# A change to a kernel

A Trainium2 kernel in raw Bass. Each change is traced through the code before it is run; then its result is given, and at the end why.

## The inputs

From the reference program:

~~~python
D_MODEL = 1024
BATCH = 1
SEQ = 128
DEPTH = 2
DEC_BATCH = 1
DEC_SEQ = 512
PAST_LEN = 128
GRID_W = 64
MLA_HEADS = 8
Q_LORA = 384
KV_LORA = 256
QK_NOPE = 64
QK_ROPE = 32
V_HEAD = 64
MLA_W = MLA_HEADS * V_HEAD
SOFTMAX_SCALE = (QK_NOPE + QK_ROPE) ** -0.5
ROPE_BASE = 10000.0
Q_BLOCK = 128
CONV_W = 256
CONV_K = 31
GMLP_W = 256
GMLP_GROUPS = 4
GMLP_CHUNK = 128
POOL_W = 256
POOL_WINDOWS = (2, 4, 8, 16)
POOL_GROUPS = 4
N_BRANCH = 4
D_FF = 2816
FFN_K = 3
NORM_EPS = 1e-6
OFF_KV = Q_LORA
OFF_CONV = OFF_KV + KV_LORA + QK_ROPE
OFF_GMLP = OFF_CONV + 2 * CONV_W
OFF_POOL = OFF_GMLP + 2 * GMLP_W
OFF_GATE = OFF_POOL + POOL_W
D_IN = OFF_GATE + N_BRANCH * D_MODEL
kernel_name = "hybrid_diffusion_parallel_mla_conv_gmlp_pool_step"
~~~

The reference program's inputs, by name, type and shape:

~~~text
x_prompt: float32 [1, 128, 1024]
x_sample: float32 [1, 512, 1024]
cache_ckv: float32 [1, 2, 128, 256]
cache_kpe: float32 [1, 2, 128, 32]
c: float32 [1, 1024]
c_ctx: float32 [1024]
ada_w: float32 [2, 1024, 6144]
ada_b: float32 [2, 6144]
pre_mix_g: float32 [2, 1024]
post_mix_g: float32 [2, 1024]
pre_ffn_g: float32 [2, 1024]
post_ffn_g: float32 [2, 1024]
w_in: float32 [2, 1024, 6048]
b_gate: float32 [2, 4096]
q_norm_g: float32 [2, 384]
w_q_b: float32 [2, 384, 768]
kv_norm_g: float32 [2, 256]
w_kv_b: float32 [2, 256, 1024]
w_o_mla: float32 [2, 512, 1024]
conv_dw: float32 [2, 31, 256]
conv_dw_b: float32 [2, 256]
conv_ln_g: float32 [2, 256]
conv_ln_b: float32 [2, 256]
w_conv_out: float32 [2, 256, 1024]
gmlp_ln_g: float32 [2, 256]
gmlp_ln_b: float32 [2, 256]
gmlp_ws: float32 [2, 4, 128, 128]
gmlp_bs: float32 [2, 4, 128]
w_gmlp_out: float32 [2, 256, 1024]
pool_w: float32 [2, 4, 64, 64]
pool_scale: float32 [2, 256]
w_pool_out: float32 [2, 256, 1024]
w_out: float32 [2, 1024, 1024]
ffn_up: float32 [2, 1024, 5632]
ffn_dw: float32 [2, 3, 5632]
ffn_dw_b: float32 [2, 5632]
ffn_down: float32 [2, 2816, 1024]
~~~

## The kernel

This version passes the check below. Parts that the changes do not touch are left out, as marked.

~~~python
from contextlib import ExitStack
import numpy as np
import concourse.bass as bass
from concourse import mybir
from concourse.alu_op_type import AluOpType as ALU
F32 = mybir.dt.float32
F32R = mybir.dt.float32r
I32 = mybir.dt.int32
ACT = mybir.ActivationFunctionType
AX = mybir.AxisListType
P = 128
DEPTH = 2
D_MODEL = 1024
DC = D_MODEL // P
SEQ, DEC_SEQ, PAST = 128, 512, 128
GRID_W = 64
HEADS, QK_NOPE, QK_ROPE, V_HEAD = 8, 64, 32, 64
QK = QK_NOPE + QK_ROPE
SOFTMAX_SCALE = QK ** -0.5
ROPE_BASE = 10000.0
Q_LORA, KV_LORA = 384, 256
QC, KVC = Q_LORA // P, KV_LORA // P
# ... lines 23 to 34 left out
SAMPLE0 = SEQ + 2
TOK = SAMPLE0 + DEC_SEQ + 2
HALF = TOK // 2
REGIONS = ((0, SEQ, 0), (SAMPLE0, DEC_SEQ, 1))
# ... lines 39 to 41 left out
NKEY = KEYS + SEQ
# ... lines 43 to 61 left out
ADA = 3 * DC
ADA_MIX, ADA_G = 2 * DC, DC
ADA_LOADS = 4
ADA_SLOTS, ADA_PARTS = 2, 3
# ... lines 66 to 68 left out
N_PAIRS = HEADS // 2
# ... lines 70 to 88 left out
SQ_HEAD, SQ_P1, SQ_OUT, SQ_GAP2, SQ_DOWN, SQ_LAYER = 0, 8, 13, 21, 29, 37
# ... lines 90 to 93 left out
PCOL, NPARAM = {}, 0
# ... lines 95 to 104 left out
def trunk_kernel(nc, x_in, cond_in, w_ada, w_lin, w_merge, w_pair, params_in, tables_in, ctx_ckv, ctx_kpe, const_in,
                 y_out, ckv_out, kpe_out):
    with ExitStack() as ctx:
# ... lines 108 to 121 left out
        ones = const[:, P:2 * P]
# ... lines 123 to 128 left out
        cond = sb("cond", 2 * DC, shape=[DC, 2])
# ... lines 130 to 141 left out
        def u(name, start, words, dt=F32, shape=None):
            assert start % 8 == 0 and start + words <= U_WORDS, (name, start + words, U_WORDS)
            return sb(name, words, dt, u0 + 4 * start, shape)
        yb = u("yb", 0, DC * TOK, shape=[DC, TOK])
        qa = u("qa", 0, QC * TOK, shape=[QC, TOK])
        ckv = u("ckv", 1936, KVC * NKEY, shape=[KVC, NKEY])
        v_pair = u("v_pair", 3472, NKEY, shape=[6, P])
        q_raw = u("q_raw", 4240, 2 * TOK, shape=[2, TOK])
        q_rot = u("q_rot", 5528, 2 * DEC_SEQ, shape=[2, DEC_SEQ])
        k_t = u("k_t", 6552, 2 * NKEY, shape=[2, NKEY])
        probs = u("probs", 8088, 2 * KEYS, shape=[2, KEYS])
        probs_t = u("probs_t", 9368, 5 * DEC_SEQ, shape=[5, DEC_SEQ])
        probs_tp = u("probs_tp", 11928, SEQ)
        diag_kv = u("diag_kv", 12056, NBLK * P, shape=[NBLK, P])
        kv_raw = u("kv_raw", 9368, KVC * TOK, shape=[KVC, TOK])
# ... lines 157 to 170 left out
        mg_hi = u("mg_hi", A_END, DC * TOK, F32R, shape=[DC, TOK])
        mg_lo = u("mg_lo", A_END + DC * TOK, DC * TOK, F32R, shape=[DC, TOK])
        E0 = A_END + 2 * DC * TOK
        sq = u("sq", E0, 2 * TOK, shape=[2, TOK])
# ... lines 175 to 180 stand in the diff
        gate_t = u("gate_t", E0, 4 * TOK, shape=[4, TOK])
        macc = u("macc", E0 + 4 * TOK, TOK)
        mtmp = u("mtmp", E0 + 3224, TOK)
        ws_t = u("ws_t", E0 + 3872, 4 * P)
        pw = u("pw", E0 + 4512, 10 * P)
# ... lines 186 to 190 left out
        ada_raw = u("ada_raw", E0 + 3872, ADA_SLOTS * D_MODEL, shape=[ADA_SLOTS, D_MODEL])
        ada_part = u("ada_part", E0 + 3872 + ADA_SLOTS * D_MODEL, ADA_PARTS * 2 * P, shape=[ADA_PARTS, 2, P])
        a_hi = u("a_hi", F0, 2 * TOK, F32R, shape=[2, TOK])
        a_lo = u("a_lo", F0 + 2 * TOK, 2 * TOK, F32R, shape=[2, TOK])
        ps = ctx.enter_context(nc.psum_tensor("ps", [P, 8, 512], F32))
        def pset(s):
            return ps[:, 2 * s:2 * s + 2, :]
        def halves(s, lo=0, hi=P):
            return ps[lo:hi, 2 * s:2 * s + 2, 0:HALF]
        def line(s, n, lo=0, hi=P):
            return pset(s).rearrange("p a b -> p (a b)")[lo:hi, 0:n]
        def region(s, g, lo=0, hi=P):
            return ps[lo:hi, 2 * s + g, 0:(SEQ, DEC_SEQ)[g]]
        def two(ap):
            return ap.rearrange("p (a b) -> p a b", a=2)
        def sem(name):
            return ctx.enter_context(nc.semaphore(name))
# ... lines 208 to 213 left out
        set_full = [sem(f"set_full{s}") for s in range(4)]
        set_empty = [sem(f"set_empty{s}") for s in range(4)]
        layer_free = sem("layer_free")
        par_loaded = sem("par_loaded")
# ... lines 218 to 223 stand in the diff
        conv1_done = sem("conv1_done")
        ctx_loaded = sem("ctx_loaded")
        pw_loaded = sem("pw_loaded")
        pw_used = sem("pw_used")
        halo_zero = sem("halo_zero")
        cond_tanh = sem("cond_tanh")
        cond_ready = sem("cond_ready")
# ... lines 231 to 250 left out
        q_part = sem("q_part")
# ... lines 252 to 274 left out
        def ring_round(L, phase, k):
            return L * RING_LAYER + (RING0[phase] + k)
        def set_use(L, phase, s, k):
# ... lines 278 to 283 stand in the diff
        @block.sync
        def _(sp):
            sp.dma_start(const[:, :], const_in).then_inc(const_in_place, 16)
            sp.dma_start(cond[:, :, :], cond_in).then_inc(const_in_place, 16)
# ... lines 288 to 295 left out
            with sp.Fori(0, DEPTH) as L:
# ... lines 297 to 301 left out
                sp.dma_start(ckv[:, :, DEC_SEQ:KEYS], ctx_ckv[bass.ds(L, 1)].rearrange("a p c n -> (a p) c n")).then_inc(ctx_loaded, 16)
                for hd in range(2):
                    sp.dma_start(k_t[QK_NOPE:QK, hd, DEC_SEQ:KEYS], ctx_kpe[bass.ds(L, 1)].rearrange("a p n -> (a p) n")).then_inc(ctx_loaded, 16)
                sp.dma_start(ws_t[:, :], tables_in[bass.ds(L, 1), :, 1024:1536].rearrange("a p n -> (a p) n")).then_inc(ws_loaded, 16)
                load_linear(L, "p1", 2, P1_BLOCKS // SLOTS - 2)
                for p in range(N_PAIRS):
                    sp.wait_ge(pw_used, L * N_PAIRS + (p + 1))
                    sp.dma_start(pw[:, :], w_pair[bass.ds(L * N_PAIRS + p, 1)].rearrange("a p n -> (a p) n")).then_inc(pw_loaded, 16)
                with sp.Fori(0, DC) as d:
                    at = 0
                    for b, n in enumerate(MERGE_SIZES):
# ... lines 313 to 325 left out
        def _(pool):
# ... lines 327 to 368 left out
        def _(pe):
            def begin(L, phase, s, k):
                pe.wait_ge(set_empty[s], set_use(L, phase, s, k + 1))
            def product(L, phase, r, s, blocks, rhs, k_wait=None):
                total = sum(n for _, _, n in blocks)
                k = 0
                for b, (slot, nth, n) in enumerate(blocks):
                    pe.wait_ge(w_split[slot], ring_round(L, phase, nth + 1) + r)
# ... lines 377 to 386 left out
                    last.then_inc(set_full[s] if b == len(blocks) - 1 else w_used[slot], 1)
            def h_part(k):
                return h_hi[:, k, :], h_lo[:, k, :]
            def first_group(L, phase, rhs, k_wait):
                for k in range(DC):
# ... lines 392 to 394 left out
                    for s in range(4):
# ... lines 396 to 400 left out
                        if k == DC - 1:
                            last.then_inc(set_full[s], 1)
                    if k < DC - 1:
                        last.then_inc(w_used[k % SLOTS], 1)
            def ada(n, part, s, at=0):
                pe.wait_ge(ada_summed, n)
                for g in range(2):
                    pe.matmul(ps[:, 2 * s, HALF + at + g:HALF + at + g + 1], ada_part[:, part, g, :], ones[:, 0:1], start=True, stop=True)
            def two_blocks(j):
                return [((2 * j) % SLOTS, 2 * j // SLOTS, TILES), ((2 * j + 1) % SLOTS, (2 * j + 1) // SLOTS, TILES)]
            def sum_over_partitions(L, phase, s, k, n, src=sq_sum):
                begin(L, phase, s, k)
                pe.wait_ge(sum_ready, n)
                for b in range(NBLK):
                    last = pe.matmul(ps[:, 2 * s, b:b + 1], src[:, BLOCK_COL[b]:BLOCK_COL[b] + P], ones[:, 0:1],
                                     start=True, stop=True)
                last.then_inc(set_full[s], 1)
            def spread(L, phase, s, k, n, src=diag):
                begin(L, phase, s, k)
                pe.wait_ge(diag_ready, n)
                pe.matmul(ps[:, 2 * s, 0:P], ones, src[:, 0, :], start=True, stop=True)
                pe.matmul(ps[:, 2 * s + 1, :], ones, src[:, 1:NBLK, :].rearrange("p a b -> p (a b)"),
                          start=True, stop=True).then_inc(set_full[s], 1)
# ... lines 424 to 426 left out
            def x_rms(L, phase, k, n_diag, sq0):
                begin(L, phase, 3, 0)
                pe.matmul(ps[:, 6, 0:NBLK], ident, zeros, start=True, stop=False)
                for c in range(DC):
                    pe.wait_ge(sq_ready, L * SQ_LAYER + (sq0 + c + 1))
                    for b in range(NBLK):
                        last = pe.matmul(ps[:, 6, b:b + 1], sq[:, c % 2, BLOCK_COL[b]:BLOCK_COL[b] + P], ones[:, 0:1],
                                         start=False, stop=(c == DC - 1 and b == NBLK - 1))
                    last.then_inc(sq_used if c < DC - 1 else set_full[3], 1)
                spread(L, phase, 1, k, n_diag + 1)
            pe.wait_ge(const_in_place, 32)
            pe.wait_ge(cond_ready, 1)
# ... lines 439 to 448 stand in the diff
                uses = [0, 0, 0, 0]
                def p1_tile(t):
                    s = P1_SET[t]
# ... lines 452 to 473 left out
                for b in range(NBLK):
                    s, bank = (0, b // 2) if b < 4 else (1, 0)
# ... lines 476 to 478 left out
                    for c in range(2):
                        last = pe.transpose(ps[:, 2 * s + bank, (b % 2) * 256 + c * P:(b % 2) * 256 + (c + 1) * P],
                                            br[:, c, BLOCK_COL[b]:BLOCK_COL[b] + P], ident)
                    if b >= 3:
                        last.then_inc(set_full[s], 1)
# ... lines 484 to 487 left out
                for c in range(2):
                    begin(L, "p1", c, uses[c])
                    uses[c] += 1
                    for b in range(NBLK):
                        for g in range(2):
                            out = ps[64 * g:64 * g + 64, 2 * c + min(b, 1), max(b - 1, 0) * P:max(b - 1, 0) * P + P]
                            last = pe.matmul(out, tok_major[:, b, c * P + 64 * g:c * P + 64 * g + 64],
                                             ws_t[:, (2 * c + g) * P:(2 * c + g + 1) * P], start=True, stop=True)
                    last.then_inc(set_full[c], 1)
                p1_tile(14)
                p1_tile(15)
# ... lines 499 to 518 stand in the diff
                    for b in range(6):
                        for k in range(KVC):
                            last = pe.matmul(ps[:, 2 + b // 4, (b % 4) * P:(b % 4 + 1) * P], ckv[:, k, b * P:(b + 1) * P],
                                             pw[:, (8 + k) * P:(9 + k) * P], start=(k == 0), stop=(k == KVC - 1))
                    last.then_inc(set_full[1], 1)
                def scores(p, i, use):
                    hd, j, s = i // 5, i % 5, i % 2
                    pe.wait_ge(set_empty[s], use(s, i // 2) + 1)
                    if j == 0:
                        pe.wait_ge(q_ready, (L * N_PAIRS + p) * 2 + (hd + 1))
                        pe.wait_ge((k_ready, k2_ready)[hd], L * N_PAIRS + p + 1)
                    if j < 4:
                        pe.matmul(ps[:, 2 * s, :], q_rot[0:QK, hd, j * P:(j + 1) * P], k_t[0:QK, hd, 0:DEC_SEQ],
                                  start=True, stop=True)
                        last = pe.matmul(ps[:, 2 * s + 1, 0:PAST], q_raw[0:QK, hd, SAMPLE0 + j * P:SAMPLE0 + (j + 1) * P],
                                         k_t[0:QK, hd, DEC_SEQ:KEYS], start=True, stop=True)
                    else:
                        last = pe.matmul(ps[:, 2 * s, 0:SEQ], q_raw[0:QK, hd, 0:SEQ], k_t[0:QK, hd, KEYS:NKEY],
                                         start=True, stop=True)
                    last.then_inc(set_full[s], 1)
                def transposes(p, i, use):
                    pe.wait_ge(set_empty[2], use(2, i) + 1)
                    pe.wait_ge(probs_ready, (L * N_PAIRS + p) * 10 + (i + 1))
                    for b in range(5 if i % 5 < 4 else 1):
                        last = pe.transpose(ps[:, 4 + b // 4, (b % 4) * P:(b % 4 + 1) * P], probs[:, i % 2, b * P:(b + 1) * P], ident)
                    last.then_inc(set_full[2], 1)
                def weighted(p, hd, use):
                    pe.wait_ge(set_empty[3], use(3, hd) + 1)
                    pe.wait_ge(pt_ready, (L * N_PAIRS + p) * 10 + 5 * (hd + 1))
                    if hd == 0:
                        pe.wait_ge(v_ready, L * N_PAIRS + p + 1)
                    vs = slice(hd * V_HEAD, (hd + 1) * V_HEAD)
                    for b in range(5):
                        pe.matmul(ps[0:V_HEAD, 7, :], v_pair[:, b, vs], probs_t[:, b, :], start=(b == 0), stop=(b == 4))
                    pe.matmul(ps[0:V_HEAD, 6, 0:SEQ], v_pair[:, 5, vs], probs_tp[:, :], start=True, stop=True).then_inc(set_full[3], 1)
                def pair(p, use, expand_next):
                    scores(p, 0, use)
                    scores(p, 1, use)
# ... lines 557 to 573 stand in the diff
                    pe.wait_ge(pool_ready, L * 2 + (c + 1))
                    w = tables[:, 768 + c * P:768 + (c + 1) * P]
                    for j in range(2):
                        last = pe.matmul(ps[:, 2 * (2 + c) + j, 0:HALF], w, br[:, 8 + c, j * HALF:(j + 1) * HALF], start=True, stop=True)
                    last.then_inc(set_full[2 + c], 1)
                with pe.Fori(0, N_PAIRS - 1) as p:
                    pair(p, lambda s, k: set_use(L, "pair", s, k) + p * PAIR_USES[s], True)
                pe.wait_ge(conv_done, L + 1)
                pe.wait_ge(conv1_done, L + 1)
                for b in range(NBLK):
                    s, bank = (0, b // 2) if b < 4 else (1, 0)
                    if b in (0, 4):
                        begin(L, "ln", s, 0)
                    at = 0 if b == 0 else SEQ + HALO + (b - 1) * P
                    for c in range(2):
                        last = pe.transpose(ps[:, 2 * s + bank, (b % 2) * 256 + c * P:(b % 2) * 256 + (c + 1) * P],
                                            conv_acc[:, c, at:at + P], ident)
                    if b >= 3:
                        last.then_inc(set_full[s], 1)
                pair(N_PAIRS - 1, lambda s, k: set_use(L, "lastpair", s, k), False)
                pe.wait_ge(conv_norm, L + 1)
                for c in range(2):
                    begin(L, "lnback", 2 + c, 0)
                    for b in range(NBLK):
                        last = pe.transpose(ps[:, 2 * (2 + c) + min(b, 1), max(b - 1, 0) * P:max(b - 1, 0) * P + P],
                                            conv_tok[:, b, c * P:(c + 1) * P], ident)
                    last.then_inc(set_full[2 + c], 1)
                with pe.Fori(0, DC) as d:
                    b0 = gate = 0
                    for s, half, branch in MERGE_PLAN:
# ... lines 604 to 606 left out
                        pe.wait_ge(set_empty[s], set_use(L, "merge", s, half + 1) + d * 2)
# ... lines 608 to 632 left out
                with pe.Fori(0, FFC // 2 - 1) as i:
                    for j in range(4):
                        pe.wait_ge(set_empty[j], set_use(L, "up", j, 2) + i)
# ... lines 636 to 639 left out
                def down_chunk(pass_, chunk, nth, slot, par_, start, stop):
                    pe.wait_ge(w_split[slot], ring_round(L, "down", 1) + nth)
                    pe.wait_ge(a_ready, L * (2 * FFC) + chunk + 1)
                    for s in range(4):
# ... lines 644 to 653 left out
                        if stop:
                            last.then_inc(set_full[s], 1)
                    if not stop:
                        last.then_inc(w_used[slot], 1)
# ... lines 658 to 668 left out
        def _(ac):
            def full(L, phase, s, k):
                ac.wait_ge(set_full[s], set_use(L, phase, s, k + 1))
# ... lines 672 to 674 left out
            def release_after_square(s, L, n, i=0):
                ac.wait_ge(sq_ready, L * SQ_LAYER + (n + 1) + i)
                ac.sem_inc(set_empty[s], 1)
# ... lines 678 to 699 left out
            ac.activation(cond_t[:, :, :], cond[:, :, :], ACT.Tanh, scale=0.5).then_inc(cond_tanh, 1)
            def load_ada(slot, L, n, i=0):
                row = L * (2 * ADA) + (ADA_MIX + n) + i
                ac.dma_start(ada_raw[:, slot, :], w_ada[bass.ds(row, 1)].rearrange("a p n -> (a p) n")).then_inc(ada_loaded[slot], 16)
            def keep_ada(s, dst, at=0):
                ac.activation(dst, ps[:, 2 * s, HALF + at:HALF + at + 2], ACT.Copy).then_inc(mod_ready, 1)
            def column(t, k):
                return t[:, bass.ds(k, 1), :].rearrange("p a b -> p (a b)")
            for i in range(ADA_LOADS):
                part = slice(i * ADA_MIX // ADA_LOADS, (i + 1) * ADA_MIX // ADA_LOADS)
                ac.dma_start(ada_pre[:, part, :], w_ada[part].rearrange("a p n -> p a n")).then_inc(ada_pre_loaded[i], 16)
            full(0, "head", 0, -1)
            ac.activation(mod[:, 0:ADA_MIX, :].rearrange("p a b -> p (a b)"), ps[:, 0, 0:2 * ADA_MIX], ACT.Copy).then_inc(mod_ready, 1)
            ac.wait_ge(mod_ready, 1)
            ac.sem_inc(mod_ready, ADA_MIX - 1)
            ac.sem_inc(set_empty[0], 1)
            ac.sem_inc(layer_free, 1)
            with ac.Fori(0, DEPTH) as L:
# ... lines 718 to 726 left out
                for t in range(QC + KVC):
                    s = tile_done(t)
                    dst = qa[:, t, :] if t < QC else kv_raw[:, t - QC, :]
                    ac.activation(two(dst), halves(s), ACT.Copy).then_inc(p1_copied, 1)
                    square(two(sq[:, t % 2, :]), halves(s), L, SQ_P1 + t, t == 0)
                    release_after_square(s, L, SQ_P1 + t)
                def copied(s):
                    ac.wait_ge(set_empty[s], set_use(L, "p1", s, uses[s] + 1))
                    ac.sem_inc(p1_copied, 1)
                s = tile_done(5)
                ac.activation(two(kpe_raw[64:P, :]), halves(s, 64, P), ACT.Copy).then_inc(set_empty[s], 1)
                copied(s)
                for c in range(2):
                    s = tile_done(6 + c)
                    ac.activation(two(br[:, c, :]), halves(s), ACT.Gelu).then_inc(set_empty[s], 1)
                    ac.wait_ge(set_empty[s], set_use(L, "p1", s, uses[s] + 1))
# ... lines 743 to 745 left out
                for c in range(2):
                    s = tile_done(8 + c)
                    ac.activation(two(br[:, 6 + c, :]), halves(s), ACT.Gelu).then_inc(set_empty[s], 1)
                for c in range(2):
                    s = tile_done(10 + 3 * c)
                    ac.activation(two(br[:, 2 + c, :]), halves(s), ACT.Tanh, scale=0.5).then_inc(set_empty[s], 1)
                    s = tile_done(11 + 3 * c)
                    ac.activation(two(br[:, 4 + c, :]), halves(s), ACT.Copy).then_inc(set_empty[s], 1)
# ... lines 754 to 756 left out
                    p0, in_first = 2 * EDGE + SEQ, HALF - SAMPLE0
                    ac.activation(pool_x[:, EDGE:EDGE + SEQ], ps[:, 2 * s, 0:SEQ], ACT.Copy)
                    ac.activation(pool_x[:, p0:p0 + in_first], ps[:, 2 * s, SAMPLE0:HALF], ACT.Copy)
                    ac.activation(pool_x[:, p0 + in_first:p0 + DEC_SEQ], ps[:, 2 * s + 1, 0:DEC_SEQ - in_first], ACT.Copy)\
                        .then_inc(set_empty[s], 1)
                    copied(s)
                assert uses == [4, 4, 6, 6], uses
# ... lines 764 to 781 stand in the diff
                    ac.sem_inc(pw_used, 1)
                def exp_item(p, i, use):
                    n, s, keys = (L * N_PAIRS + p) * 10 + (i + 1), i % 2, KEYS if i % 5 < 4 else SEQ
# ... lines 785 to 789 left out
                def copy_item(p, i, use):
                    j = i % 5
                    ac.wait_ge(set_full[2], use(2, i) + 1)
                    if i == 0:
                        ac.wait_ge(attn_ready, (L * N_PAIRS + p) * 2 + 1)
                    if i == 5:
                        ac.wait_ge(set_full[3], use(3, 0) + 1)
                    if j < 4:
                        ac.activation(probs_t[:, :, j * P:(j + 1) * P], line(2, KEYS).rearrange("p (a b) -> p a b", a=5),
                                      ACT.Copy).then_inc(pt_ready, 1)
                    else:
                        ac.activation(probs_tp[:, :], line(2, SEQ), ACT.Copy).then_inc(pt_ready, 1)
                    ac.wait_ge(pt_ready, (L * N_PAIRS + p) * 10 + (i + 1))
                    ac.sem_inc(set_empty[2], 1)
                def pair(p, use, expand_next):
                    for i in range(11):
                        if i < 10:
# ... lines 807 to 815 stand in the diff
                        .then_inc(set_empty[2 + c], 1)
                with ac.Fori(0, N_PAIRS - 1) as p:
                    pair(p, lambda s, k: set_use(L, "pair", s, k) + p * PAIR_USES[s], True)
                pair(N_PAIRS - 1, lambda s, k: set_use(L, "lastpair", s, k), False)
                def convolution_branch():
                    for c in range(2):
                        full(L, "lnback", 2 + c, 0)
                        for c0, m, g in REGIONS:
                            last = ac.activation(br[:, 4 + c, c0:c0 + m], region(2 + c, g), ACT.Identity,
                                                 scale=par[:, PCOL["conv_ln_g"] + c:PCOL["conv_ln_g"] + c + 1],
                                                 bias=par[:, PCOL["conv_ln_b"] + c:PCOL["conv_ln_b"] + c + 1])
                        last.then_inc(set_empty[2 + c], 1)
                        ac.wait_ge(set_empty[2 + c], set_use(L, "lnback", 2 + c, 2))
                        for c0, m, g in REGIONS:
                            last = ac.activation(hx[:, c, c0:c0 + m], br[:, 4 + c, c0:c0 + m], ACT.Tanh, scale=0.5)
# ... lines 831 to 835 left out
                for n, c in enumerate(SPLIT_ORDER):
# ... lines 837 to 839 left out
                    ac.activation(br_hi[:, c, :], br[:, c, :], ACT.Copy).then_inc(br_part, 1)
                ac.wait_ge(br_ready, (L + 1) * 10)
                with ac.Fori(0, DC) as d:
                    for b, (s, k) in enumerate((s, k) for s, k, branch in MERGE_PLAN if branch is None):
                        ac.wait_ge(set_full[s], set_use(L, "merge", s, k + 1) + d * 2)
# ... lines 845 to 850 left out
                        ac.activation(two(gate_t[:, b, :]), halves(s), ACT.Tanh, scale=0.5, bias=half_gate[:, bass.ds(d + BRANCHES[b] * DC, 1)])\
# ... lines 852 to 855 left out
                    ac.activation(chunk(mg_hi, d), macc[:, :], ACT.Copy, scale=0.5).then_inc(mg_part, 1)
                ac.wait_ge(mg_ready, (L + 1) * DC)
                for i in range(2):
                    for j in range(4):
                        full(L, "out", j, i)
                        if i or j == 3:
                            ac.sem_inc(w_used[(2 * j + 1) % SLOTS], 1)
# ... lines 863 to 871 stand in the diff
                    for j in range(4):
                        q = j // 2
                        ac.wait_ge(set_full[j], set_use(L, "up", j, 1) + i)
# ... lines 875 to 882 left out
                        ac.activation(two(up_x[:, j, 2:2 + TOK]), halves(j), ACT.Copy).then_inc(up_copied, 1)
                        ac.wait_ge(up_copied, L * (2 * FFC) + (j + 1) + i * 4)
                        ac.sem_inc(set_empty[j], 1)
                        if j % 2 == 1:
# ... lines 887 to 890 left out
                            ac.activation(up_t[:, q, :], up_y[:, 2 * q, :], ACT.Tanh, scale=0.5).then_inc(up_tanh, 1)
                def hi_part(n, k, i=0):
# ... lines 893 to 897 left out
                    ac.activation(a_hi[:, n % 2, :], src, ACT.Copy).then_inc(a_part, 1)
# ... lines 899 to 902 left out
                def outputs(q):
                    for s in range(4):
                        full(L, "down", s, q)
                        if s == 3:
# ... lines 907 to 915 stand in the diff
                        hi_part(n0, 0)
                        outputs(0)
                        hi_part(n0 + 1, 1)
# ... lines 919 to 925 left out
        def _(dv):
            def full(L, phase, s, k):
                dv.wait_ge(set_full[s], set_use(L, phase, s, k + 1))
            def chunk(t, k):
                return t[:, bass.ds(k, 1), :].rearrange("p a b -> p (a b)")
            def add_square(sums, b, L, n, i=0):
                dv.wait_ge(sq_ready, L * SQ_LAYER + (n + 1) + i)
                dv.tensor_tensor(sums[:, :], sums[:, :], sq[:, b, :], ALU.add).then_inc(sq_used, 1)
                dv.drain()
            def inverse_root(src, scale):
                dv.tensor_scalar(var_e, src, scale, EPS, ALU.mult, ALU.add)
                dv.drain()
                dv.tensor_scalar(rstd.bitcast(I32), var_e.bitcast(I32), -0.5, 1597463007.0, ALU.mult, ALU.add)
                dv.drain()
                for _ in range(3):
                    dv.tensor_tensor(nw_a, rstd, rstd, ALU.mult)
                    dv.drain()
                    dv.scalar_tensor_tensor(out=nw_b, in0=nw_a, scalar=-0.5, in1=var_e, op0=ALU.mult, op1=ALU.mult)
                    dv.drain()
                    dv.scalar_tensor_tensor(out=rstd, in0=nw_b, scalar=1.5, in1=rstd, op0=ALU.add, op1=ALU.mult)
                    dv.drain()
            def diagonals(dst):
                dv.tensor_tensor(dst[:, :, :], ident[:, None, :].broadcast_to([P, NBLK, P]),
                                 rstd[:, :, None].broadcast_to([P, NBLK, P]), ALU.mult).then_inc(diag_ready, 1)
            def rms(L, phase, s, k, width, dst):
                full(L, phase, s, k)
# ... lines 952 to 971 stand in the diff
                dv.drain()
                g = par[:, PCOL[post_g]:PCOL[post_g] + DC, None].broadcast_to([P, DC, 2])
                dv.tensor_tensor(mod_g[:, :, :], mod[:, tile:tile + ADA_G, :], g, ALU.mult)
                dv.drain()
            def update_x(L, phase, n_inv):
                rms(L, phase, 1, 0, D_MODEL, diag)
                dv.wait_ge(inv_ready, n_inv)
                for c in range(DC + 1):
                    if c < DC:
                        for c0, m, g in REGIONS:
                            dv.scalar_tensor_tensor(out=yb[:, c, c0:c0 + m], in0=yb[:, c, c0:c0 + m], scalar=mod_g[:, c, g:g + 1],
                                                    in1=inv_rms[:, c0:c0 + m], op0=ALU.mult, op1=ALU.mult)
                    if 1 <= c <= DC:
                        for c0, m, g in REGIONS:
                            last = dv.tensor_tensor(x[:, c - 1, c0:c0 + m], x[:, c - 1, c0:c0 + m], yb[:, c - 1, c0:c0 + m], ALU.add)
                        last.then_inc(x_new, 1)
                    dv.drain()
            def next_h(L, phase, n, n_inv, n_mod, tile, ada_tile, pre_g):
                if phase == "head":
                    dv.wait_ge(par_loaded, (L + 1) * 32)
                    dv.tensor_scalar(half_gate[:, :], par[:, PCOL["b_gate"]:PCOL["b_gate"] + 4 * DC], 0.5, None, ALU.mult)
                dv.wait_ge(mod_ready, n_mod)
                m = mod[:, tile:tile + ADA_MIX, :]
                bias = par[:, PCOL["ada_b"] + ada_tile:PCOL["ada_b"] + ada_tile + ADA_MIX, None].broadcast_to([P, ADA_MIX, 2])
                dv.tensor_tensor(m, m, bias, ALU.add)
                dv.drain()
                g = par[:, PCOL[pre_g]:PCOL[pre_g] + DC, None].broadcast_to([P, DC, 2])
                dv.scalar_tensor_tensor(out=mod_a[:, :, :], in0=mod[:, tile + DC:tile + 2 * DC, :], scalar=1.0, in1=g, op0=ALU.add, op1=ALU.mult)
# ... lines 1000 to 1019 left out
            def layernorm(L, phase, k, dst):
                def src(b):
                    return ps[:, b // 2, (b % 2) * 256:(b % 2) * 256 + 256]
# ... lines 1023 to 1031 left out
                for b in range(NBLK):
                    dv.tensor_scalar(dst[:, b, :], src(b), mean_var[:, b, 0:1], rstd[:, b:b + 1], ALU.subtract, ALU.mult)
# ... lines 1034 to 1036 left out
            def rotate(dst, pe_rows, swapped_rows):
                dv.scalar_tensor_tensor(out=hx[64:96, 0, 0:DEC_SEQ], in0=pe_rows, scalar=1.0, in1=rope[64:96, :], op0=ALU.mult, op1=ALU.mult)
                dv.scalar_tensor_tensor(out=hx[64:96, 1, 0:DEC_SEQ], in0=swapped_rows, scalar=1.0, in1=rope[96:P, :], op0=ALU.mult, op1=ALU.mult)
                dv.drain()
                return dv.tensor_tensor(dst, hx[64:96, 0, 0:DEC_SEQ], hx[64:96, 1, 0:DEC_SEQ], ALU.add)
# ... lines 1042 to 1045 left out
            for c in (SEQ, TOK - 2):
                dv.memset(h_hi[:, :, c:c + 2].bitcast(F32), 0.0)
                dv.memset(h_lo[:, :, c:c + 2].bitcast(F32), 0.0)
            dv.wait_ge(cond_tanh, 1)
# ... lines 1050 to 1057 stand in the diff
                dv.memset(sq_sum_kv[:, :], 0.0)
                dv.memset(pool_x[:, :], 0.0)
                dv.drain()
                dv.sem_inc(pool_x_free, 1)
                for c in range(QC):
                    add_square(sq_sum, c % 2, L, SQ_P1 + c)
                dv.sem_inc(sum_ready, 1)
                for c in range(KVC):
                    add_square(sq_sum_kv, (QC + c) % 2, L, SQ_P1 + QC + c)
                dv.sem_inc(sum_ready, 1)
                dv.wait_ge(p1_copied, L * 10 + 6)
                rotate(k_t[64:96, 0, 0:DEC_SEQ], kpe_raw[64:96, SAMPLE0:SAMPLE0 + DEC_SEQ], kpe_raw[96:P, SAMPLE0:SAMPLE0 + DEC_SEQ])
                for hd in range(2):
                    dv.tensor_copy(k_t[64:96, hd, KEYS:NKEY], kpe_raw[64:96, 0:SEQ])
                dv.drain()
                dv.tensor_copy(k_t[64:96, 1, 0:DEC_SEQ], k_t[64:96, 0, 0:DEC_SEQ])
# ... lines 1074 to 1077 left out
                for c in range(QC):
                    for c0, m, g in REGIONS:
                        dv.scalar_tensor_tensor(out=qa[:, c, c0:c0 + m], in0=qa[:, c, c0:c0 + m], scalar=par[:, PCOL["q_norm_g"] + c:PCOL["q_norm_g"] + c + 1],
                                                in1=region(0, g), op0=ALU.mult, op1=ALU.mult)
# ... lines 1082 to 1084 left out
                for c in range(KVC):
                    for c0, m, g in REGIONS:
                        to = 0 if g else KEYS
                        dv.scalar_tensor_tensor(out=ckv[:, c, to:to + m], in0=kv_raw[:, c, c0:c0 + m], scalar=par[:, PCOL["kv_norm_g"] + c:PCOL["kv_norm_g"] + c + 1],
# ... lines 1089 to 1156 left out
                def expand(p, use, k):
                    n = L * N_PAIRS + p
                    for hd in range(2):
                        dv.wait_ge(q_part, n * 2 + (hd + 1))
                        sample = slice(SAMPLE0, SAMPLE0 + DEC_SEQ)
                        rotate(q_rot[64:96, hd, :], q_raw[64:96, hd, sample], q_raw[96:P, hd, sample])
                        dv.drain()
                        dv.sem_inc(q_ready, 1)
                    dv.wait_ge(set_full[0], use(0, k + 1) + 1)
                    dv.tensor_copy(k_t[0:QK_NOPE, 1, :], line(0, NKEY, 64, P)).then_inc(k2_ready, 1)
                    dv.wait_ge(k2_ready, n + 1)
                    dv.wait_ge(k_ready, n + 1)
                    dv.sem_inc(set_empty[0], 1)
                def max_item(p, i, use):
                    s, keys = i % 2, KEYS if i % 5 < 4 else SEQ
                    dv.wait_ge(set_full[s], use(s, i // 2) + 1)
                    dv.tensor_reduce(neg_max[:, s:s + 1], line(s, keys), AX.X, ALU.max, negate=True).then_inc(max_ready, 1)
                def normalise_item(p, i):
                    s, keys = i % 2, KEYS if i % 5 < 4 else SEQ
                    dv.wait_ge(exp_ready, (L * N_PAIRS + p) * 10 + (i + 1))
                    dv.reciprocal(inv_sum[:, s:s + 1], exp_sum[:, s:s + 1])
                    dv.drain()
                    dv.tensor_scalar(probs[:, s, 0:keys], probs[:, s, 0:keys], inv_sum[:, s:s + 1], None, ALU.mult).then_inc(probs_ready, 1)
                def head_out(p, hd, use):
                    dv.wait_ge(set_full[3], use(3, hd) + 1)
# ... lines 1182 to 1191 left out
                def pair(p, use, expand_next):
# ... lines 1193 to 1227 left out
                def merge_step(d, last_step=False):
                    for b, (s, k) in enumerate((s, k) for s, k, branch in MERGE_PLAN if branch is not None):
                        if b == 1:
                            ada(1, ada_use(L, 1, 1) + d, 1)
                        elif b == 2:
                            ada(0, ada_use(L, 0, 2) + d * 2, 2)
                        dv.wait_ge(set_full[s], set_use(L, "merge", s, k + 1) + d * 2)
# ... lines 1235 to 1237 left out
                        dv.scalar_tensor_tensor(out=two(dst[:, :]), in0=two(gate_t[:, b, :]), scalar=1.0, in1=halves(s),
                                                op0=ALU.add, op1=ALU.mult).then_inc(set_empty[s], 1)
                        dv.drain()
                        if b:
                            last = dv.tensor_tensor(macc[:, :], macc[:, :], mtmp[:, :], ALU.add)
# ... lines 1243 to 1246 left out
                    dv.scalar_tensor_tensor(out=chunk(mg_lo, d), in0=macc[:, :], scalar=0.5, in1=chunk(mg_hi, d),
                                            op0=ALU.mult, op1=ALU.subtract).then_inc(mg_ready, 1)
                    dv.drain()
                    if not last_step:
                        ada(0, ada_use(L, 0, 3) + d * 2, 0)
                with dv.Fori(0, DC - 1) as d:
                    merge_step(d)
                merge_step(DC - 1, last_step=True)
                dv.memset(sq_sum[:, :], 0.0)
                dv.drain()
                for i in range(2):
# ... lines 1258 to 1265 stand in the diff
                update_x(L, "gap2", L * NINV + 2)
                next_h(L, "gap2", L * 2 + 1, L * NINV + 3, mods(L, ADA), MOD_FFN, ADA, "pre_ffn_g")
                for j in range(4):
                    dv.memset(up_x[:, j, 0:2], 0.0)
                    dv.memset(up_x[:, j, 2 + TOK:4 + TOK], 0.0)
# ... lines 1271 to 1278 stand in the diff
                            return par[:, i * 4 + at:i * 4 + at + 1] if isinstance(i, int) else par[:, bass.ds(i * 4 + at, 1)]
                        if last_step and q == 1:
                            lo_part(0, 0)
                            lo_part(1, 1)
                        dv.wait_ge(up_copied, L * (2 * FFC) + (2 * q + 2) + i * 4)
                        for v in range(2):
                            j = 2 * q + v
                            dv.tensor_scalar(up_y[:, j, :], up_x[:, j, 2:2 + TOK], col("ffn_dw", v, 1), col("ffn_dw_b", v), ALU.mult, ALU.add)
                        for tap in (0, 2):
                            dv.drain()
                            for v in range(2):
                                j = 2 * q + v
                                last = dv.scalar_tensor_tensor(out=up_y[:, j, :], in0=up_x[:, j, 1 + tap:1 + tap + TOK], scalar=col("ffn_dw", v, tap),
                                                               in1=up_y[:, j, :], op0=ALU.mult, op1=ALU.add)
# ... lines 1293 to 1295 left out
                        dv.scalar_tensor_tensor(out=up_t[:, q, :], in0=up_t[:, q, :], scalar=1.0, in1=up_y[:, 2 * q, :], op0=ALU.add, op1=ALU.mult)
                        dv.drain()
                        dst = act[:, 2 * i + q, :] if isinstance(i, int) else chunk(act, i * 2 + q)
                        dv.scalar_tensor_tensor(out=dst, in0=up_t[:, q, :], scalar=0.5, in1=up_y[:, 2 * q + 1, :],
                                                op0=ALU.mult, op1=ALU.mult).then_inc(act_ready, 1)
# ... lines 1301 to 1312 left out
                for q in range(2):
# ... lines 1314 to 1323 left out
                    for n in range(SLOTS):
                        if q == 0:
                            slot, half = n // 2, n % 2
# ... lines 1327 to 1332 left out
def _tiles(w, cols):
    n_l, k, _ = w.shape
    t = np.stack([w[:, :, c:c + P] for c in cols], 1)
    return t.reshape(n_l, len(cols), k // P, P, P).transpose(0, 1, 3, 2, 4)
def _blocks(t):
    n_l, n, _, k, _ = t.shape
# ... lines 1339 to 1368 left out
def kernel(**inputs):
# ... lines 1370 to 1388 left out
    ada = _tiles(a["ada_w"], range(0, 6 * D_MODEL, P))
# ... lines 1390 to 1393 left out
    ada = ada.reshape(ld, 2 * ADA, P, D_MODEL)
    parts = [ada[0, :ADA_MIX]]
    for n in range(ld):
        after = ada[n + 1, :ADA_MIX] if n + 1 < ld else np.zeros_like(ada[0, :ADA_MIX])
# ... lines 1398 to 1436 left out
    for name, shape in (("y", (DC, P, TOK)), ("ckv", (ld, P, KVC, SEQ)), ("kpe", (ld, QK_ROPE, SEQ))):
# ... lines 1438 to 1446 left out
~~~

## The check

Each version is built for the chip and then run in the instruction-level simulator with its race detector on. The run must end, and the outputs must be finite and agree with the reference within bounds. A version can fail by a data race, a semaphore race, a deadlock, NaN or inf, wrong values, a read of memory that it has not written, or a refusal by the build. The simulator fills memory that was never written with NaN and refuses most reads of bytes that still belong to an earlier tile. The race detector takes semaphore waits and drains, with what follows from them, as order. Queue order serves between TensorE's matmuls and transposes, except in the row-tile case below; on another engine it does not order a compute instruction's write after an earlier compute instruction's read, whatever the distance. It also counts as data races, when nothing orders them, two engines on one PSUM bank and 32-partition quadrant, reads included; two matmuls from different row tiles of one tiling mode into one bank and quadrant; and two Pool instructions in which different Q7 cores both read or both write the same 16 partitions, the cores being counted from each operand's start partition. A wait on an engine's compute instruction covers its earlier compute instructions. Most reads of SBUF or PSUM bytes last written under another tensor's name are refused, padding included.

## Change 1, to the kernel above

~~~diff
--- before.py
+++ after.py
@@ -175,6 +175,7 @@
         sq_sum = u("sq_sum", E0 + 2 * TOK, TOK)
         inv_rms = u("inv_rms", E0 + 2 * TOK, TOK)
         ada_pre = u("ada_pre", 0, ADA_MIX * D_MODEL, shape=[ADA_MIX, D_MODEL])
+        ada_pre_part = u("ada_pre_part", ADA_MIX * D_MODEL, ADA_MIX * P, shape=[ADA_MIX // 2, 2, P])
         conv_tmp = u("conv_tmp", E0, 656)
         hx = u("hx", E0 + 1936, 2 * TOK, shape=[2, TOK])
         diag = u("diag", E0 + 3224, NBLK * P, shape=[NBLK, P])
@@ -218,6 +219,7 @@
         ws_loaded = sem("ws_loaded")
         ada_loaded = [sem(f"ada_loaded{s}") for s in range(ADA_SLOTS)]
         ada_pre_loaded = [sem(f"ada_pre_loaded{i}") for i in range(ADA_LOADS)]
+        ada_pre_summed = sem("ada_pre_summed")
         inv_ready = sem("inv_ready")
         ada_summed = sem("ada_summed")
         mod_ready = sem("mod_ready")
@@ -278,6 +280,9 @@
             return L * SET_LAYER[s] + (SET_PRE[s] + SET0[phase][s] + k)
         def ada_use(L, slot, k):
             return L * ADA_LAYER[slot] + k
+        def pre_tiles(i):
+            t = range(i * ADA_MIX // ADA_LOADS, (i + 1) * ADA_MIX // ADA_LOADS)
+            return t[0::2], t[1::2]
         def mods(L, k):
             return L * (2 * ADA) + (ADA_MIX + k)
         block = ctx.enter_context(nc.Block())
@@ -439,10 +444,16 @@
             pe.wait_ge(set_empty[0], 1)
             for i in range(ADA_LOADS):
                 pe.wait_ge(ada_pre_loaded[i], 16)
-                for t in range(i * ADA_MIX // ADA_LOADS, (i + 1) * ADA_MIX // ADA_LOADS):
+                for t in pre_tiles(i)[0]:
                     for k in range(DC):
                         last = pe.matmul(ps[:, 0, 2 * t:2 * t + 2], ada_pre[:, t, k * P:(k + 1) * P], cond[:, k, :],
                                          start=(k == 0), stop=(k == DC - 1))
+            for i in range(ADA_LOADS):
+                for t in pre_tiles(i)[1]:
+                    n = t // 2
+                    pe.wait_ge(ada_pre_summed, n + 1)
+                    for g in range(2):
+                        last = pe.matmul(ps[:, 0, 2 * t + g:2 * t + g + 1], ada_pre_part[:, n, g, :], ones[:, 0:1], start=True, stop=True)
             last.then_inc(set_full[0], 1)
             with pe.Fori(0, DEPTH) as L:
                 x_rms(L, "head", 0, L * NDIAG, SQ_HEAD)
@@ -499,20 +510,21 @@
                 assert tuple(uses) == (6, 6, 6, 6), uses
                 pe.wait_ge(qkv_ready, L + 1)
                 pe.wait_ge(ctx_loaded, (L + 1) * 48)
-                def expand_qk(phase, p, use, k0, k1):
-                    pe.wait_ge(pw_loaded, (L * N_PAIRS + p + 1) * 16)
-                    for hd in range(2):
-                        pe.wait_ge(set_empty[hd], use(hd, (k0, k1)[hd]) + 1)
-                        for g, (c0, n, _) in enumerate(REGIONS):
-                            for k in range(QC):
-                                last = pe.matmul(ps[:, 2 * hd + g, 0:n], pw[:, (3 * hd + k) * P:(3 * hd + k + 1) * P],
-                                                 qa[:, k, c0:c0 + n], start=(k == 0), stop=(k == QC - 1))
-                        last.then_inc(set_full[hd], 1)
-                    pe.wait_ge(set_empty[0], use(0, k0 + 1) + 1)
+                def expand_q(p, hd, use, k):
+                    if hd == 0:
+                        pe.wait_ge(pw_loaded, (L * N_PAIRS + p + 1) * 16)
+                    pe.wait_ge(set_empty[hd], use(hd, k) + 1)
+                    for g, (c0, n, _) in enumerate(REGIONS):
+                        for c in range(QC):
+                            last = pe.matmul(ps[:, 2 * hd + g, 0:n], pw[:, (3 * hd + c) * P:(3 * hd + c + 1) * P],
+                                             qa[:, c, c0:c0 + n], start=(c == 0), stop=(c == QC - 1))
+                    last.then_inc(set_full[hd], 1)
+                def expand_k(use, k):
+                    pe.wait_ge(set_empty[0], use(0, k) + 1)
                     for bank, (c0, n) in enumerate(((0, 512), (512, NKEY - 512))):
-                        for k in range(KVC):
-                            last = pe.matmul(ps[:, bank, 0:n], pw[:, (6 + k) * P:(7 + k) * P], ckv[:, k, c0:c0 + n],
-                                             start=(k == 0), stop=(k == KVC - 1))
+                        for c in range(KVC):
+                            last = pe.matmul(ps[:, bank, 0:n], pw[:, (6 + c) * P:(7 + c) * P], ckv[:, c, c0:c0 + n],
+                                             start=(c == 0), stop=(c == KVC - 1))
                     last.then_inc(set_full[0], 1)
                 def expand_v(use, k1):
                     pe.wait_ge(set_empty[1], use(1, k1) + 1)
@@ -557,17 +569,21 @@
                     for i in range(10):
                         if i + 2 < 10:
                             scores(p, i + 2, use)
+                        elif expand_next:
+                            expand_q(p + 1, i - 8, use, 5)
                         transposes(p, i, use)
                         if i == 5:
                             weighted(p, 0, use)
                     if expand_next:
-                        expand_qk("pair", p + 1, use, 5, 5)
+                        expand_k(use, 6)
                     weighted(p, 1, use)
                     if expand_next:
                         expand_v(use, 6)
                 def first_use(s, k):
                     return set_use(L, "expand", s, k)
-                expand_qk("expand", 0, first_use, 0, 0)
+                for hd in range(2):
+                    expand_q(0, hd, first_use, 0)
+                expand_k(first_use, 1)
                 expand_v(first_use, 1)
                 for c in range(2):
                     begin(L, "expand", 2 + c, 0)
@@ -764,18 +780,19 @@
                 ac.wait_ge(qkv_ready, L + 1)
                 ac.dma_start(ckv_out[bass.ds(L, 1)].rearrange("a p c n -> (a p) c n"), ckv[:, :, KEYS:NKEY]).then_inc(qkv_out, 16)
                 ac.dma_start(kpe_out[bass.ds(L, 1)].rearrange("a p n -> (a p) n"), k_t[QK_NOPE:QK, 0, KEYS:NKEY]).then_inc(qkv_out, 16)
-                def expand(p, use, k):
+                def expanded_q(p, hd, use, k):
                     n = L * N_PAIRS + p
-                    for hd in range(2):
-                        ac.wait_ge(set_full[hd], use(hd, k) + 1)
-                        ac.activation(q_raw[:, hd, 0:SEQ], region(hd, 0), ACT.Copy, scale=SOFTMAX_SCALE)
-                        ac.activation(q_raw[:, hd, SAMPLE0:SAMPLE0 + DEC_SEQ], region(hd, 1), ACT.Copy, scale=SOFTMAX_SCALE)
-                        ac.activation(q_rot[0:QK_NOPE, hd, :], region(hd, 1, 0, QK_NOPE), ACT.Copy, scale=SOFTMAX_SCALE).then_inc(q_part, 1)
-                        ac.wait_ge(q_part, n * 2 + (hd + 1))
-                        ac.sem_inc(set_empty[hd], 1)
-                    ac.wait_ge(set_full[0], use(0, k + 1) + 1)
+                    ac.wait_ge(set_full[hd], use(hd, k) + 1)
+                    ac.activation(q_raw[:, hd, 0:SEQ], region(hd, 0), ACT.Copy, scale=SOFTMAX_SCALE)
+                    ac.activation(q_raw[:, hd, SAMPLE0:SAMPLE0 + DEC_SEQ], region(hd, 1), ACT.Copy, scale=SOFTMAX_SCALE)
+                    ac.activation(q_rot[0:QK_NOPE, hd, :], region(hd, 1, 0, QK_NOPE), ACT.Copy, scale=SOFTMAX_SCALE).then_inc(q_part, 1)
+                    ac.wait_ge(q_part, n * 2 + (hd + 1))
+                    ac.sem_inc(set_empty[hd], 1)
+                def expanded_kv(p, use, k):
+                    n = L * N_PAIRS + p
+                    ac.wait_ge(set_full[0], use(0, k) + 1)
                     ac.activation(k_t[0:QK_NOPE, 0, :], line(0, NKEY, 0, QK_NOPE), ACT.Copy).then_inc(k_ready, 1)
-                    ac.wait_ge(set_full[1], use(1, k + 1) + 1)
+                    ac.wait_ge(set_full[1], use(1, k) + 1)
                     ac.activation(v_pair[:, :, :].rearrange("p a b -> p (a b)"), line(1, NKEY), ACT.Copy).then_inc(v_ready, 1)
                     ac.wait_ge(v_ready, n + 1)
                     ac.sem_inc(set_empty[1], 1)
@@ -807,9 +824,15 @@
                             exp_item(p, i, use)
                         if i >= 1:
                             copy_item(p, i - 1, use)
+                        if i >= 9 and expand_next:
+                            expanded_q(p + 1, i - 9, use, 5)
                     if expand_next:
-                        expand(p + 1, use, 5)
-                expand(0, lambda s, k: set_use(L, "expand", s, k), 0)
+                        expanded_kv(p + 1, use, 6)
+                def first_use(s, k):
+                    return set_use(L, "expand", s, k)
+                for hd in range(2):
+                    expanded_q(0, hd, first_use, 0)
+                expanded_kv(0, first_use, 1)
                 for c in range(2):
                     full(L, "expand", 2 + c, 0)
                     ac.activation(two(br[:, 8 + c, :]), halves(2 + c), ACT.Copy, scale=par[:, PCOL["pool_scale"] + c:PCOL["pool_scale"] + c + 1])\
@@ -863,9 +886,8 @@
                         if i == 1 and j >= 2:
                             load_ada(j - 2, L, ADA + j)
                             keep_ada(j, mod[:, FFC + j - 2, :])
-                        ac.activation(two(yb[:, i * 4 + j, :]), halves(j), ACT.Copy)
                         square(two(sq[:, j % 2, :]), halves(j), L, SQ_OUT + 4 * i + j, False)
-                        release_after_square(j, L, SQ_OUT + 4 * i + j)
+                        ac.activation(two(yb[:, i * 4 + j, :]), halves(j), ACT.Copy).then_inc(set_empty[j], 1)
                 keep_inv_rms(L, "gap2", 2, 0, L * NINV + 2)
                 next_h(L, "gap2", 1, SQ_GAP2, L * 2 + 1, L * NINV + 3)
                 def up_step(i, first=False, last=False):
@@ -907,9 +929,8 @@
                             ac.sem_inc(w_used[((q + 1) * FFC - 1) % SLOTS], 1)
                         if q == 1 and s < 2:
                             keep_ada(s, mod[:, s, :])
-                        ac.activation(two(yb[:, 4 * q + s, :]), halves(s), ACT.Copy)
                         square(two(sq[:, s % 2, :]), halves(s), L, SQ_DOWN + 4 * q + s, q == 0 and s == 0)
-                        release_after_square(s, L, SQ_DOWN + 4 * q + s)
+                        ac.activation(two(yb[:, 4 * q + s, :]), halves(s), ACT.Copy).then_inc(set_empty[s], 1)
                 for q in range(2):
                     n0 = q * FFC
                     if q == 1:
@@ -952,20 +973,27 @@
                 inverse_root(ps[:, 2 * s, 0:NBLK], 1.0 / width)
                 dv.sem_inc(set_empty[s], 1)
                 diagonals(dst)
+            def sum_tiles(tiles, signal, chunks=(0, DC)):
+                for k in range(*chunks):
+                    for w, acc in tiles:
+                        for g in range(2):
+                            if k == 0:
+                                last = dv.tensor_scalar(acc[:, g, :], w[:, k * P:(k + 1) * P], cond[:, k, g:g + 1], None, ALU.mult)
+                            else:
+                                last = dv.scalar_tensor_tensor(out=acc[:, g, :], in0=w[:, k * P:(k + 1) * P], scalar=cond[:, k, g:g + 1],
+                                                               in1=acc[:, g, :], op0=ALU.mult, op1=ALU.add)
+                        if k == DC - 1:
+                            last.then_inc(signal, 1)
+                    if k < DC - 1:
+                        dv.drain()
             def ada(slot, use, part, chunks=(0, DC)):
                 if chunks[0] == 0:
                     dv.wait_ge(ada_loaded[slot], use * 16)
-                for k in range(*chunks):
-                    for g in range(2):
-                        w, acc = ada_raw[:, slot, k * P:(k + 1) * P], ada_part[:, part, g, :]
-                        if k == 0:
-                            dv.tensor_scalar(acc, w, cond[:, k, g:g + 1], None, ALU.mult)
-                        else:
-                            last = dv.scalar_tensor_tensor(out=acc, in0=w, scalar=cond[:, k, g:g + 1], in1=acc, op0=ALU.mult, op1=ALU.add)
-                    if k < DC - 1:
-                        dv.drain()
-                if chunks[1] == DC:
-                    last.then_inc(ada_summed, 1)
+                sum_tiles([(ada_raw[:, slot, :], ada_part[:, part, :, :])], ada_summed, chunks)
+            def both_slots(use):
+                for slot in range(2):
+                    dv.wait_ge(ada_loaded[slot], use(slot) * 16)
+                sum_tiles([(ada_raw[:, slot, :], ada_part[:, slot, :, :]) for slot in range(2)], ada_summed)
             def output_gain(tile, ada_tile, post_g):
                 bias = par[:, PCOL["ada_b"] + ada_tile:PCOL["ada_b"] + ada_tile + ADA_G, None].broadcast_to([P, ADA_G, 2])
                 dv.tensor_tensor(mod[:, tile:tile + ADA_G, :], mod[:, tile:tile + ADA_G, :], bias, ALU.add)
@@ -1050,8 +1078,12 @@
             dv.tensor_scalar(cond_t[:, :, :], cond_t[:, :, :], 0.5, 0.5, ALU.mult, ALU.add)
             dv.drain()
             dv.tensor_tensor(cond[:, :, :], cond[:, :, :], cond_t[:, :, :], ALU.mult).then_inc(cond_ready, 1)
+            dv.drain()
             dv.wait_ge(x_loaded, 16 * DC)
             dv.sem_inc(x_new, DC)
+            for i in range(ADA_LOADS):
+                dv.wait_ge(ada_pre_loaded[i], 16)
+                sum_tiles([(ada_pre[:, t, :], ada_pre_part[:, t // 2, :, :]) for t in pre_tiles(i)[1]], ada_pre_summed)
             with dv.Fori(0, DEPTH) as L:
                 next_h(L, "head", L * 2, L * NINV + 1, mods(L, 0), MOD_MIX, 0, "pre_mix_g")
                 dv.memset(sq_sum[:, :], 0.0)
@@ -1258,8 +1290,7 @@
                     for j in range(4):
                         add_square(sq_sum, j % 2, L, SQ_OUT + 4 * i + j)
                     if i == 0:
-                        for slot in range(2):
-                            ada(slot, ada_use(L, slot, (2 * DC, DC)[slot] + 1), slot)
+                        both_slots(lambda slot: ada_use(L, slot, (2 * DC, DC)[slot] + 1))
                 dv.sem_inc(sum_ready, 1)
                 dv.wait_ge(mod_ready, mods(L, ADA))
                 output_gain(MOD_MIX_G, ADA_MIX, "post_mix_g")
@@ -1271,8 +1302,7 @@
                 dv.drain()
                 def up_step(i, last_step=False):
                     if not (isinstance(i, int) and i == 0):
-                        for slot in range(2):
-                            ada(slot, ada_use(L, slot, (2 * DC, DC)[slot] + 1) + i, slot)
+                        both_slots(lambda slot: ada_use(L, slot, (2 * DC, DC)[slot] + 1) + i)
                     for q in range(2):
                         def col(name, v, tap=0):
                             at = PCOL[name] + tap * 2 * FFC + 2 * q + v
~~~

### Trace

1. Hunks in order.
 - `ada_pre_part`: new SBUF view, words 16384 to 18432 of the shared region.
 - New semaphore `ada_pre_summed`; new helper `pre_tiles`.
 - PE prelude: even tiles as before, odd tiles from `ada_pre_part` into bank 0.
 - PE `expand_qk` split into `expand_q` and `expand_k`; `expand_q` moved to trips 8 and 9 of `pair`.
 - ACT `expand` split into `expanded_q` and `expanded_kv`; `expanded_q` moved to trips 9 and 10.
 - ACT `out` and `down`: square first, then copy, which now increments `set_empty`.
 - DVE `sum_tiles`, `ada`, `both_slots`; a drain and prelude sums; two call sites changed.

2. Extent of `ada_pre_part`. ADA_MIX is 16, so the view needs 16*128 = 2048 words, and [8, 2, 128] is 2048. 16384 is a multiple of 8. U_WORDS and A_END are left out. The buffers printed late in the region reach E0+3872+2048+768, and E0 is A_END+10304, so growth beyond the region is not indicated by the printed lines.

3. Who else writes words 16384 to 18432 early? Candidates such as `sq` and `sq_sum` may alias it. ACT writes `sq` only after `full(0, "head", 0, -1)`, which needs `last.then_inc(set_full[0], 1)` on the final odd-tile matmul, and that covers earlier PE reads. DVE memsets `sq_sum` after `next_h`, which waits on `mod_ready`. `layer_free` is incremented after the same wait. Pool's early lines are left out. The printed writers are all ordered.

4. Prelude values. With ADA_LOADS 4, `pre_tiles(0)` gives (0, 2) and (1, 3); `pre_tiles(3)` gives (12, 14) and (13, 15). The odd slot is n = t//2: 0, 1 first, 6, 7 last. DVE increments once per tile at k = 7, in order, so `ada_pre_summed` reaches n+1 after tile n. PE waits for n+1. The counts agree. Is the value right? `acc[p, m]` is the sum over k of w[p, kP+m]*cond[p, k, g]; the matmul with `ones[:, 0:1]` sums over p, the same as eight accumulated matmuls. Columns 2t+g match the even tiles' layout.

5. Can an odd tile's `start=True` spoil an even group? The Trainium skill's PSUM page says that it clears bits over the bank and quadrants, not data. All even groups have stopped by then, and the odd ones are single matmuls that overwrite. No group is open, so nothing is lost.

6. Does DVE read finished `cond`? The in-place product is followed by the new `dv.drain()`. In `sum_tiles`, each k below 7 ends in a drain before acc is read again; at k = 7 the next call touches other accumulators. `ada_pre` is waited for by `ada_pre_loaded[i]` at 16 on DVE too. Operands are SBUF with a [P, 1] scalar, legal on VectorE.

7. Could the prelude lock? PE now needs DVE, which first waits `x_loaded` at 16*DC. `layer_free` comes after PE's signal. The x loads are in left-out SP lines; the printed loop header follows those lines, and nothing printed makes x depend on `layer_free`. No cycle is shown.

8. Attention uses. Scores i = 0..9 take set i%2, uses 0..4. `expand_q(p+1, 0)` at i = 8 takes set 0 use 5, `expand_q(p+1, 1)` at i = 9 set 1 use 5, `expand_k` set 0 use 6, `expand_v` set 1 use 6. ACT waits 5, 5, 6, 6; DVE's `expand` waits use(0, k+1). The first expansion uses 0, 0, 1, 1 on both sides. All agree.

9. Does writing `q_raw` for p+1 early overtake scores of pair p? PE issues scores 9 at i = 7, then `expand_q` hd 0 at i = 8. ACT writes `q_raw[:, 0]` after `set_full[0]` from that later matmul. The tensor-engine page has matmuls complete in program order, so scores 0..9 are read out. Head 1 follows scores 9 likewise. DVE rotated the previous values before `q_ready` allowed those scores. Ordered.

10. Does the moved order deadlock? PE at i = 8 needs set 0 empty after exp 8, which needs scores 8 and the probs slot last transposed at 6, both issued earlier. ACT at 9 does exp 9, copy 8 (PE transposes 8 come after `expand_q` hd 0), then `expanded_q` hd 0. PE at 9 needs exp 9, whose slot was transposed at 7. ACT at 10 does copy 9, then hd 1. `expand_k` needs ACT's hd 0 release; `expand_v` the hd 1 release. Every edge points backward. `pw` for p+1 is loaded after `pw_used` from pair p's expansion, so the earlier wait is met.

11. `k_t` and `v_pair`. `expanded_kv` writes `k_t` after use 6 of set 0, later than all scores, and `v_pair` after `expand_v`, which PE issues after `weighted(p, 1)`. No old reader remains.

12. Removed `release_after_square`: does PE reuse banks before the square has read them? The copy is a later ACT instruction, and by the check's rule a wait on it covers earlier ones, the square and `keep_ada` included. `yb` is read by DVE after `inv_ready`, which ACT raises later still. `sq` reuse depends on `sq_used`; the body of `square` is left out, but its call order among squares is unchanged. Closed.

13. `both_slots` waits both loads first. In `out`, uses 17 and 9 were left by merge; the loads at i = 1, j = 2 and 3 serve `up_step(1)`. Can a load overwrite a slot being summed? Tile 0's increment fires after its k = 7 sum, and slot 1 has its own later one; loads follow `set_full[2]` and `set_full[3]` respectively. The wait on each slot's load also keeps DVE off `ada_part` until PE has read it. ACT's up loads are partly left out; nothing printed makes slot 1's load depend on slot 0's sum of the same step.

14. Forecast. No certain fault was followed to an end. The riskiest new access is the early write of `q_raw` during pair p; `last.then_inc(set_full[hd], 1)` in `expand_q`, after scores 9 on PE, closes it. Residual doubt lies in the unseen early users of the shared region and ACT's left-out up loads. The version is expected to pass.

Verdict before the run: it passes the check (chance of passing: 83 in 100).

### Result

The version passed the check.

## Why change 1 passed

A near version failed with a data race:

~~~text
RaceCondition: Single-core race (core 0)
READ(cond_58) without proper synchronization with prior op WRITE(cond_58) which is DVE instruction #6, but this READ is only synchronized with DVE instructions through #5.
Prior Instruction I-6457 : DVE TensorTensor out=[dt.float32@cond_58_set:[[16, 128], [1, 16]]] in=[dt.float32@cond_58_set:[[16, 128], [1, 16]], dt.float32@cond_t_59_set:[[16, 128], [1, 16]]] op=AluOpType.mult  update:S[cond_ready]++1
[cut]
~~~

From that version to this one:

~~~diff
--- before.py
+++ after.py
@@ -1079,4 +1079,5 @@
             dv.drain()
             dv.tensor_tensor(cond[:, :, :], cond[:, :, :], cond_t[:, :, :], ALU.mult).then_inc(cond_ready, 1)
+            dv.drain()
             dv.wait_ge(x_loaded, 16 * DC)
             dv.sem_inc(x_new, DC)
~~~

The place most easily broken is the new prelude read of `cond` on DVE. The change makes `sum_tiles` take `cond[:, k, g:g + 1]` as a per-partition scalar, soon after DVE itself writes `cond` in place with `dv.tensor_tensor(cond[:, :, :], cond[:, :, :], cond_t[:, :, :], ALU.mult).then_inc(cond_ready, 1)`.

PE waits on `cond_ready`, but DVE does not. The added `dv.drain()` right after the product is what orders the write before the first `dv.tensor_scalar` of `sum_tiles`. The waits on `x_loaded` and `ada_pre_loaded[i]` concern DMAs and say nothing about the product.

The near version differs by that drain alone. Its message names the `TensorTensor` with `update:S[cond_ready]++1`, DVE instruction #6, as the unsynchronized write, the reader being synchronized only through #5. The reading instruction is cut; likely it is the first `dv.tensor_scalar` on `cond`.

The deciding rule is in the message and the check's statement: waits and drains count as order. The Trainium skill's VectorE page agrees for the chip: a `[P, 1]` scalar operand that the preceding DVE op, a `tensor_reduce`, had written was measured stale without a semaphore or an intervening op. Whether this near version would read stale on a chip is not run.

The trace in hindsight. The forecast was right. Step 6 decided it: it names the new drain between the product and the reads. Step 14 instead calls the early `q_raw` write the riskiest access; the near version's failure is at `cond`.

In step 13 the reason "The wait on each slot's load also keeps DVE off `ada_part` until PE has read it" rests partly on left-out lines: in `out`, `load_ada` is printed after `full(L, "out", j, i)`, but PE's calls of `ada` and ACT's merge and up loads are not printed.

Steps 2, 3, 7, 12 and 13 rested partly on left-out lines: region size, early Pool writers, x loads, the body of `square`, ACT's up loads. The pass settles those doubts for the check, not for the chip.

To carry over. When a change makes VectorE read, as a per-partition scalar, a buffer that VectorE itself has just written for another engine, check for a drain or a wait between the two; the semaphore that the other engine waits on does not order VectorE's own read.
